# A change to a kernel

A Trainium2 kernel in Tile for eight cores. Each change is traced through the code before it is run; then its result is given, and at the end why.

## The inputs

From the reference program:

~~~python
D_MODEL = 2048
BATCH = 1
SEQ = 512
DEPTH = 1
W_CONV = D_MODEL // 2
CONV_GROUPS = 8
W_MLSTM = D_MODEL - W_CONV
N_HEADS_M = 4
HEAD_DIM_M = W_MLSTM // N_HEADS_M
CONV_WIDTH = 3
CHUNK = 64
D_FF = 5632
LN_EPS = 1e-5
HEAD_NORM_EPS = 1e-6
N_IN = 3 * W_CONV + 4 * W_MLSTM + 2 * N_HEADS_M
kernel_name = "hybrid_shortconv_mlstm_convffn_deepnorm"
_drawn_inputs = setup_float32
def setup_float32(seed: int = 0) -> dict:
    key = jax.random.key(0)
    ks = jax.random.split(key, 16)
    beta = (8 * DEPTH) ** -0.25
    nrm = jax.random.normal
    x = nrm(ks[0], (BATCH, SEQ, D_MODEL), jnp.float32)
    col_scale = jnp.ones((N_IN,), jnp.float32)
    col_scale = col_scale.at[2 * W_CONV:3 * W_CONV].set(beta)
    col_scale = col_scale.at[3 * W_CONV + 2 * W_MLSTM:3 * W_CONV + 3 * W_MLSTM].set(beta)
    w_in = nrm(ks[1], (DEPTH, D_MODEL, N_IN), jnp.float32) * (D_MODEL ** -0.5) * col_scale
    b_i = 0.1 * nrm(ks[2], (DEPTH, N_HEADS_M), jnp.float32)
    b_f = jnp.linspace(3.0, 6.0, N_HEADS_M, dtype=jnp.float32) + 0.1 * nrm(ks[3], (DEPTH, N_HEADS_M), jnp.float32)
    b_gates = jnp.concatenate([b_i, b_f], axis=-1)
    w_sc_conv = nrm(ks[4], (DEPTH, CONV_WIDTH, W_CONV), jnp.float32) * (CONV_WIDTH ** -0.5)
    mh_gain = 1.0 + 0.02 * nrm(ks[5], (DEPTH, W_MLSTM), jnp.float32)
    w_out = nrm(ks[6], (DEPTH, D_MODEL, D_MODEL), jnp.float32) * (D_MODEL ** -0.5) * beta
    ln1_g = 1.0 + 0.02 * nrm(ks[7], (DEPTH, D_MODEL), jnp.float32)
    ln1_b = 0.02 * nrm(ks[8], (DEPTH, D_MODEL), jnp.float32)
    w_up = nrm(ks[9], (DEPTH, D_MODEL, 2 * D_FF), jnp.float32) * (D_MODEL ** -0.5)
    w_ffn_conv = nrm(ks[10], (DEPTH, CONV_WIDTH, 2 * D_FF), jnp.float32) * (CONV_WIDTH ** -0.5)
    b_ffn_conv = 0.02 * nrm(ks[11], (DEPTH, 2 * D_FF), jnp.float32)
    w_down = nrm(ks[12], (DEPTH, D_FF, D_MODEL), jnp.float32) * (D_FF ** -0.5) * beta
    ln2_g = 1.0 + 0.02 * nrm(ks[13], (DEPTH, D_MODEL), jnp.float32)
    ln2_b = 0.02 * nrm(ks[14], (DEPTH, D_MODEL), jnp.float32)
    return {"x": x, "w_in": w_in, "b_gates": b_gates, "w_sc_conv": w_sc_conv,
            "mh_gain": mh_gain, "w_out": w_out, "ln1_g": ln1_g, "ln1_b": ln1_b,
            "w_up": w_up, "w_ffn_conv": w_ffn_conv, "b_ffn_conv": b_ffn_conv,
            "w_down": w_down, "ln2_g": ln2_g, "ln2_b": ln2_b}
def setup_float32(seed=0):
    import zlib
    import numpy as np
    out = dict(_drawn_inputs(seed))
    spreads = {}
    factors = {'mh_gain': 21.367,
     'ln1_g': 2.709,
     'ln1_b': 2.721,
     'b_ffn_conv': 6.774,
     'ln2_g': 7.7,
     'ln2_b': 7.74}
    for name, (base, spread) in spreads.items():
        noise = np.random.default_rng([zlib.crc32(name.encode()), seed]).standard_normal(out[name].shape)
        drawn = base * np.exp(spread * noise) if base else spread * noise
        out[name] = __import__('jax').numpy.asarray(drawn.astype(out[name].dtype))
    for name, factor in factors.items():
        out[name] = (out[name] * factor).astype(out[name].dtype)
    return out
def setup_inputs():
    return {k: jnp.asarray(v).astype(jnp.bfloat16) for k, v in setup_float32(0).items()}
~~~

## The kernel

This version passes the check below. Lines that stand in the diff are not repeated here, as marked.

~~~python
from concourse import bass, mybir
from concourse.libnrt import (
    PhysicalAddress,
    TRN2_NUM_CORES_PER_NODE,
    get_dma_mask_from_physical,
    logical_to_physical_core_id,
)
S = 512
D = 2048
FF = 5632
ALPHA = 2.0 ** 0.25
LN_EPS = 1e-5
HN_EPS = 1e-6
GROUPS = [list(range(8))]
# ... lines 15 to 28 stand in the diff
    for lg, p in enumerate(phys):
        q = phys[lg ^ 1]
        out[p] = (q, get_dma_mask_from_physical(p, q))
    return out
def kernel(tc, ins, outs):
    nc = tc.nc
    bf = mybir.dt.bfloat16
    f32 = mybir.dt.float32
    A = mybir.ActivationFunctionType
    M = mybir.AluOpType
    E = mybir.EngineType
    ds = bass.ds
    pid = nc.partition_id()
    x, w_in, w_up, w_dn, w_out = ins["x"], ins["w_in"], ins["w_up"], ins["w_down"], ins["w_out"]
    same = _partners(0) == _partners(1)
    ctxs = []
    def enter(c):
        v = c.__enter__()
        ctxs.append(c)
        return v
    P = enter(tc.sbuf_pool(name="per", bufs=1))
    PS = enter(tc.psum_pool(name="ps", bufs=6))
    PT = enter(tc.psum_pool(name="pt", bufs=2))
    def mm_tile():
        return PS.tile([128, 512], f32, name="mm", tag="mm")
    CA = 256
    wua = P.tile([128, 2, 8, 2, CA], bf, name="wua")
    wub = P.tile([128, 2, 8, 2, 704 - CA], bf, name="wub")
    wuh = P.tile([128, 2, 8, 2, 64], bf, name="wuh")
    zg = [P.tile([128, 8, S], bf, name=f"zg{j}") for j in range(2)]
    prm = P.tile([128, 128], bf, name="prm")
    prb = P.tile([64, 128], bf, name="prb")
    pe_ = P.tile([128, 36], f32, name="pe_")
    pf = P.tile([128, 44], f32, name="pf")
    gb = P.tile([128, 16, 2], bf, name="gb")
    own = P.tile([128, 2, 2], f32, name="own")
    idb = P.tile([128, 128], bf, name="idb")
    idf = P.tile([128, 128], f32, name="idf")
    onesf = P.tile([128, 128], f32, name="onesf")
    triu = P.tile([128, 128], f32, name="triu")
    mhalf = P.tile([128, 4], f32, name="mhalf")
    l2g = P.tile([128, 256], bf, name="l2g")
    l2b = P.tile([128, 256], bf, name="l2b")
    zb = P.tile([128, 2, S], bf, name="zb")
    x1a = P.tile([128, 2, S], bf, name="x1a")
    rbc = P.tile([128, S], f32, name="rbc")
    nbc = P.tile([128, S], f32, name="nbc")
    GB = P.tile([128, 11, 2], f32, name="GB")
    stg = P.tile([128, 8, 8], f32, name="stg")
    junk = P.tile([1, 4], f32, name="junk")
    early_cm = tc.sbuf_pool(name="early", bufs=1)
# ... lines 80 to 102 stand in the diff
                            fill=0.0, base=0, channel_multiplier=-1)
    nc.gpsimd.affine_select(out=triu[:], in_=onesf[:], pattern=[[1, 128]], compare_op=M.is_ge,
                            fill=0.0, base=0, channel_multiplier=-1)
    bgt = P.tile([128, 8], bf, name="bgt")
    bg = P.tile([128, 2], f32, name="bg")
    nc.scalar.dma_start(out=bgt[:], in_=ins["b_gates"][0:1, :].broadcast_to([128, 8]))
    nc.scalar.dma_start(out=prb[0:3, :], in_=ins["w_sc_conv"][0])
# ... lines 110 to 119 stand in the diff
    nc.scalar.activation(junk[:, 0:1], junk[:, 0:1], A.Softplus)
    q = nc.gpsimd
    wfc, bfc = ins["w_ffn_conv"], ins["b_ffn_conv"]
    nc.vector.tensor_copy(idb[:], idf[:])
# ... lines 124 to 182 stand in the diff
    nF = W.tile([128, 4], f32, name="nF", bufs=1)
    dga = W.tile([128, 4, 128], f32, name="dga", bufs=1)
    Mb = W.tile([128, S], f32, name="Mb", bufs=1)
    nc.scalar.activation(sp_[:], gs[:, :, ds(head + 4, 1)].rearrange("p b o -> p (b o)"), A.Softplus, scale=-1.0, bias=bg[:, 1:2])
# ... lines 187 to 197 stand in the diff
        nc.vector.scalar_tensor_tensor(acol[:], gs[:, :, ds(head, 1)].rearrange("p b o -> p (b o)"), bg[:, 0:1], Fp[:],
                                       op0=M.add, op1=M.add)
# ... lines 200 to 206 stand in the diff
            nc.tensor.matmul(abp[:, b * 128:(b + 1) * 128], lhsT=onesf[:], rhs=dga[:, b, :], start=True, stop=True)
        nc.vector.tensor_tensor_scan(Mb[:], abp[:], dga[:].rearrange("p b c -> p (b c)"), 0.0, op0=M.max, op1=M.bypass)
    ptp = PT.tile([128, 36], bf, name="tp", tag="tp")
# ... lines 210 to 219 stand in the diff
        Dm = W.tile([128, n], f32, name=f"Dm{b}", bufs=1)
        nc.scalar.activation(Dm[:, 0:n], Mb[:, b * 128:S], A.Exp, bias=acol[:, b:b + 1], scale=-1.0)
        nc.gpsimd.affine_select(out=Dm[:, 0:128], in_=Dm[:, 0:128], pattern=[[1, 128]], compare_op=M.is_ge,
                                fill=0.0, base=0, channel_multiplier=-1)
        Dms.append(Dm)
    mx = W.tile([128, 4, 128], f32, name="mx", tag="fa", bufs=3)
# ... lines 226 to 285 stand in the diff
            for s in range(b + 1):
                nc.tensor.matmul(npz.rearrange("p (h e) -> p h e", h=2), lhsT=ST[s][:, (b - s) * 128:(b - s + 1) * 128],
                                 rhs=vall[:, :, s, :], start=(s == 0), stop=(s == b))
# ... lines 289 to 299 stand in the diff
    nc.vector.reciprocal(dn_[:, 1], dn_[:, 0])
    nc.vector.tensor_tensor(dn_[:, 2], mv[:, :, 1], dn_[:, 1], op=M.mult)
    nc.vector.tensor_tensor(dn_[:, 2], dn_[:, 2], dn_[:, 1], op=M.mult)
    nc.vector.tensor_scalar(dn_[:, 2], dn_[:, 2], HN_EPS, None, op0=M.add)
    nc.gpsimd.tensor_tensor(dn_[:, 3], dn_[:, 2], mhalf[:], op=M.pow)
    nc.vector.tensor_tensor(dn_[:, 3], dn_[:, 3], dn_[:, 1], op=M.mult)
    for b in range(4):
        nc.vector.tensor_scalar(hn[:, b, :], nps[b // 2][:, (b % 2) * 256:(b % 2) * 256 + 128], mv[:, b, 0:1],
                                dn_[:, 3, b:b + 1], op0=M.subtract, op1=M.mult)
    htp = PT.tile([128, S], bf, name="tp", tag="tp")
# ... lines 310 to 317 stand in the diff
        for r in range(8):
            nc.tensor.matmul(zp[j][:], lhsT=wo[:, 8 * half + r, j * 128:(j + 1) * 128], rhs=src[:, r, :],
                             start=(half == 0 and r == 0), stop=(half == 1 and r == 7))
    def w_mm(out, i, j, r, rhs, start, stop):
        if i < 10:
            c = (i // 2) * 128
            w = wua[:, j, r, i % 2, c:c + 128] if c < CA else wub[:, j, r, i % 2, c - CA:c - CA + 128]
            nc.tensor.matmul(out, lhsT=w, rhs=rhs, start=start, stop=stop)
        else:
            nc.tensor.matmul(out, lhsT=wuh[:, j, r].rearrange("p h c -> p (h c)"), rhs=rhs, start=start, stop=stop)
    gbp = PS.tile([128, 11, 2], f32, name="mm", tag="mm")
    gbw = mm_tile()
# ... lines 330 to 336 stand in the diff
    hgs = W.tile([128, S], f32, name="hgs", tag="fa", bufs=3)
# ... lines 338 to 350 stand in the diff
    zs = [W.tile([128, S], bf, name=f"zs{j}", bufs=1) for j in range(2)]
    sq = [W.tile([128, S], bf, name=f"sq{j}", bufs=1) for j in range(2)]
# ... lines 353 to 360 stand in the diff
    load_up(wub, CA, 704 - CA, 1, 1)
    for _ in range(4):
        nc.tensor.matmul(gbw[:], lhsT=wo[:, 0, 0:128], rhs=ycv[:, 0, :], start=True, stop=True)
    for b in range(4):
        for o in range(2):
            for j in range(2):
                src = sq[j][:] if o else zb[:, j, :]
                nc.tensor.matmul(stp[:, b, o:o + 1], lhsT=src[:, b * 128:(b + 1) * 128], rhs=onesb[:],
# ... lines 369 to 376 stand in the diff
    L_cm = tc.sbuf_pool(name="late", bufs=1)
    L = L_cm.__enter__()
    w2_cm = tc.sbuf_pool(name="wk2", bufs=2)
    W = w2_cm.__enter__()
    hg = [L.tile([128, 8, S], bf, name=f"hg{i}") for i in range(5)]
    wd = L.tile([128, 8, 5, 256], bf, name="wd")
    wdh = L.tile([128, 4, 256], bf, name="wdh")
    hh = L.tile([128, 8, S], bf, name="hh")
    st2g = L.tile([128, 4, 8, 6], f32, name="st2g")
    yog = [L.tile([128, 8, 256], bf, name=f"yog{b}") for b in range(4)]
    cc_cm = tc.collective(replica_groups=GROUPS,
                          shared_outs=[t[:] for t in hg] + [hh[0:64], st2g[:]] + [t[:] for t in yog], sems=14)
    wdr = w_dn[0].rearrange("(r f) c -> f r c", r=8)
    for h in range(2):
        nc.sync.dma_start(out=wdh[64 * h:64 * h + 64], in_=wdr[640:704].rearrange("f (r h) c -> f h r c", h=2)[:, h])
    for j in range(5):
        for r in range(0, 8, 4):
            nc.sync.dma_start(out=wd[:, r:r + 4, j, :], in_=wdr[j * 128:(j + 1) * 128, r:r + 4])
    ups = {}
    gq = [(gi, j, r) for gi in (10, 5, 4, 7, 6, 9, 8) for j in range(2) for r in range(8)]
    def up_mm(i, js=(0, 1), ng=0):
        for j in js:
            for r in range(8):
                w_mm(ups[i][:], i, j, r, zg[j][:, r, :], j == 0 and r == 0, j == 1 and r == 7)
# ... lines 401 to 411 stand in the diff
    mu = W.tile([128, 4], f32, name="mu", bufs=1)
    v1 = W.tile([128, 4], f32, name="v1", bufs=1)
    v2 = W.tile([128, 4], f32, name="v2", bufs=1)
    rs = W.tile([128, 4, 2], f32, name="rs", bufs=1)
    nc.vector.tensor_scalar(mu[:], tot[:, :, 0], 1.0 / D, None, op0=M.mult)
    nc.vector.tensor_tensor(v1[:], mu[:], mu[:], op=M.mult)
    nc.vector.scalar_tensor_tensor(v2[:], tot[:, :, 1], 1.0 / D, v1[:], op0=M.mult, op1=M.subtract)
    nc.vector.tensor_scalar(v2[:], v2[:], 0.0, LN_EPS, op0=M.max, op1=M.add)
    nc.gpsimd.tensor_tensor(rs[:, :, 0], v2[:], mhalf[:], op=M.pow)
    nc.vector.scalar_tensor_tensor(rs[:, :, 1], mu[:], -1.0, rs[:, :, 0], op0=M.mult, op1=M.mult)
    dgs = {}
    for o in range(2):
        for b in range(4):
            dg = W.tile([128, 128], f32, name="dg", bufs=8)
            nc.vector.tensor_scalar(dg[:], idf[:], rs[:, b, o:o + 1], None, op0=M.mult)
            dgs[b, o] = dg
    up_mm(1, (1,))
    for o, t in ((0, rbc), (1, nbc)):
        bp = PT.tile([128, S], f32, name="tp", tag="tp")
        for b in range(4):
            nc.tensor.matmul(bp[:, b * 128:(b + 1) * 128], lhsT=onesf[:], rhs=dgs[b, o][:], start=True, stop=True)
        nc.scalar.copy(t[:], bp[:])
    cc = cc_cm.__enter__()
    sems = cc.sems
    ub = [L.tile([128, S + 2], bf, name=f"u{i}") for i in range(3)]
    for u in ub:
        nc.gpsimd.memset(u[:, 0:2], 0.0)
    accs = {}
    nbs = {}
    us = {}
    cnt = [0]
    def tap(i):
        return [pf[:, t * 5 + i // 2 + 15 * (i % 2):][:, 0:1] if i < 10 else pf[:, 30 + t:31 + t] for t in range(3)]
    def nbias(i):
        nb = W.tile([128, S], bf, name="nb", bufs=3)
        nc.gpsimd.tensor_scalar(nb[:], nbc[:], GB[:, i, 0:1], GB[:, i, 1:2], op0=M.mult, op1=M.add)
        nbs[i] = nb
    def s1(i):
        tt = W.tile([128, S], bf, name="tt")
        nc.vector.tensor_tensor(tt[:], ups[i][:], rbc[:], op=M.mult)
        u = ub[cnt[0] % 3]
        cnt[0] += 1
        nc.vector.tensor_tensor(u[:, 2:S + 2], tt[:], nbs[i][:], op=M.add)
        bc = pf[:, 33 + 5 * (i % 2) + i // 2:][:, 0:1] if i < 10 else pf[:, 43:44]
        a0 = W.tile([128, S], bf, name="a0")
        nc.scalar.activation(a0[:], u[:, 2:S + 2], A.Identity, scale=tap(i)[2], bias=bc)
        b1 = W.tile([128, S], bf, name="b1")
        nc.scalar.activation(b1[:], u[:, 1:S + 1], A.Copy, scale=tap(i)[1])
        us[i] = (u, a0, b1)
    def s3(i):
        u, a0, b1 = us[i]
        a1 = W.tile([128, S], bf, name="a1")
        nc.vector.tensor_tensor(a1[:], b1[:], a0[:], op=M.add)
        a2 = W.tile([128, S], bf, name="a2", bufs=4)
        nc.vector.scalar_tensor_tensor(a2[:], u[:, 0:S], tap(i)[0], a1[:], op0=M.mult, op1=M.add)
        accs[i] = a2
    sgs = {}
    def g1(i):
        sg = W.tile([128, S], bf, name="sg")
        if i == 10:
            nc.scalar.activation(sg[0:64, :], accs[10][64:128, :], A.Silu)
        else:
            nc.scalar.activation(sg[:], accs[i][:], A.Silu)
        sgs[i] = sg
    def g2(i):
        h = W.tile([128, S], bf, name="h")
        if i == 10:
            nc.vector.tensor_tensor(h[0:64, :], sgs[i][0:64, :], accs[10][0:64, :], op=M.mult)
            cc.remote_dma_broadcast_einops(hh[0:64], h[0:64, :], remote_sem=sems[5], repeat="R p f -> S p R f")
            cc.wait_inc(sems[5], 16, acquire=[hh[0:64]])
            hv = hh[:].rearrange("p (r h) f -> p h r f", h=2)
            nc.sync.dma_start(out=hv[64:128, 0], in_=hv[0:64, 1])
        else:
            jt = i // 2
            nc.vector.tensor_tensor(h[:], sgs[i][:], accs[i - 1][:], op=M.mult)
            cc.remote_dma_broadcast_einops(hg[jt][:], h[:], remote_sem=sems[jt], repeat="R p f -> S p R f")
            cc.wait_inc(sems[jt], 16, acquire=[hg[jt][:]])
    xt = [W.tile([128, S], f32, name=f"xt{j}", bufs=1) for j in range(2)]
    rq = []
    for j in range(2):
        rq += [lambda j=j: nc.gpsimd.tensor_tensor(xt[j][:], zb[:, j, :], rbc[:], op=M.mult),
               lambda j=j: nc.gpsimd.tensor_tensor(xt[j][:], xt[j][:], nbc[:], op=M.add),
               lambda j=j: nc.gpsimd.tensor_scalar(xt[j][:], xt[j][:], own[:, 0, j:j + 1], own[:, 1, j:j + 1], op0=M.mult, op1=M.add),
               lambda j=j: nc.gpsimd.tensor_scalar(x1a[:, j, :], xt[j][:], ALPHA, None, op0=M.mult)]
    for j in range(2):
        nc.vector.tensor_copy(wuh[:, j], wub[:, j, :, :, 640 - CA:704 - CA])
    seq = (1, 0, 3, 2, 10, 5, 4, 7, 6, 9, 8)
    nbias(1)
    nbias(0)
    def tail_(i):
        s3(i)
        if i % 2 or i == 10:
            g1(i)
        elif i % 2 == 0:
            g2(i + 1)
    for n_, i in enumerate(seq):
        prev = seq[n_ - 1] if n_ else None
        if 0 < n_ < 4:
            up_mm(i, (1,), 5)
            if n_ == 3:
                nc.scalar.copy(GB[:, 4:11, :], gbp[:, 4:11, :])
        elif n_ >= 4:
            ups[i] = mm_tile()
            up_mm(i)
        s1(i)
        for m_ in {2: (), 3: (4, 5)}.get(n_, (n_ + 2,)):
            if m_ < len(seq):
                nbias(seq[m_])
        if prev is not None and prev != 9:
            tail_(prev)
        if prev == 5:
            g2(10)
        for _ in range(2):
            if n_ >= 3 and rq:
                rq.pop(0)()
        if i == 9:
            tail_(9)
    tail_(8)
    dps = [mm_tile() for _ in range(4)]
    def dn_res(b):
        for j in range(2):
            nc.tensor.matmul(dps[b][:, j * 128:(j + 1) * 128], lhsT=x1a[:, j, b * 128:(b + 1) * 128], rhs=idb[:],
                             start=False, stop=False)
    def dn(b, jt, last=False):
        for r in range(8):
            if jt == 5:
                if r % 2 == 0:
                    nc.tensor.matmul(dps[b][:, 0:256], lhsT=hh[:, r, b * 128:(b + 1) * 128], rhs=wdh[:, r // 2, :],
                                     start=False, stop=False)
            else:
                nc.tensor.matmul(dps[b][:, 0:256], lhsT=hg[jt][:, r, b * 128:(b + 1) * 128], rhs=wd[:, r, jt, :],
                                 start=(jt == 0 and r == 0), stop=(last and r == 7))
    def fin_a(b):
        bs = W.tile([128, 6], f32, name="bs2")
        nc.vector.bn_stats(bs[:], dps[b][:, 0:256])
        cc.remote_dma_broadcast_einops(st2g[:, b], bs[:], remote_sem=sems[6 + b], repeat="R p f -> S p R f")
        cc.wait_inc(sems[6 + b], 16, acquire=[st2g[:, b]])
    def fin_b(b):
        mv = W.tile([128, 2], f32, name="mv2")
        nc.vector.bn_aggr(mv[:], st2g[:, b].rearrange("p r c -> p (r c)"))
        v = W.tile([128, 1], f32, name="v3")
        nc.vector.tensor_scalar(v[:], mv[:, 1:2], LN_EPS, None, op0=M.add)
        nc.gpsimd.tensor_tensor(v[:], v[:], mhalf[:, 0:1], op=M.pow)
        y = W.tile([128, 256], f32, name="yo1")
        nc.vector.scalar_tensor_tensor(y[:], dps[b][:, 0:256], mv[:, 0:1], l2g[:], op0=M.subtract, op1=M.mult)
        yo = W.tile([128, 256], bf, name="yo")
# ... lines 558 to 566 stand in the diff
        for jt in (5, 1, 2, 3):
            dn(b, jt)
    dn(0, 4, True)
    fin_a(0)
    dn(1, 4, True)
    fin_a(1)
    fin_b(0)
    fin_b(1)
    for b in (2, 3):
        dn(b, 0)
        dn_res(b)
        for jt in (5, 1, 2, 3):
            dn(b, jt)
        dn(b, 4, True)
        fin_a(b)
        fin_b(b)
    cc_cm.__exit__(None, None, None)
    w2_cm.__exit__(None, None, None)
    L_cm.__exit__(None, None, None)
    for c in reversed(ctxs):
        c.__exit__(None, None, None)
~~~

## The check

Each version is built for the chip and then run in the instruction-level simulator with its race detector on. The run must end, and the outputs must be finite and agree with the reference within bounds. A version can fail by a data race, a semaphore race, a deadlock, NaN or inf, wrong values, a read of memory that it has not written, or a refusal by the build. The simulator fills memory that was never written with NaN and refuses most reads of bytes that still belong to an earlier tile. Tile gives a tile its slot at its first write; tiles of one tag take their slots in the order in which the code first writes them, while other ready work may be reordered; a deadlock over slots is found when the kernel is built.

## Change 1, to the kernel above

~~~diff
--- before.py
+++ after.py
@@ -15,14 +15,19 @@
 NODE = TRN2_NUM_CORES_PER_NODE
 def input_shard_spec():
     c = ("core_a", "core_b", "hbm")
+    p = ("hbm", "core_a", "core_b")
     return {
-        "w_out": (None, None, c),
-        "w_down": (None, None, c),
+        "x": (None, None, "hbm"),
+        "w_in": (None, "hbm", None),
+        "w_out": (None, None, p),
+        "w_down": (None, None, p),
         "w_sc_conv": (None, None, c),
         "mh_gain": (None, c),
-        "ln2_g": (None, c),
-        "ln2_b": (None, c),
+        "ln2_g": (None, p),
+        "ln2_b": (None, p),
     }
+def _col(r):
+    return 4 * (r % 2) + r // 2
 def _partners(node_id_4):
     phys = [logical_to_physical_core_id(lg, node_id_4, trn_type="TRN2") for lg in range(NODE)]
     out = {}
@@ -80,23 +85,38 @@
     EP = early_cm.__enter__()
     w1_cm = tc.sbuf_pool(name="wk1", bufs=2)
     W = w1_cm.__enter__()
-    xT = EP.tile([128, 16, S], bf, name="xT")
+    xT = EP.tile([128, 8, S], bf, name="xT")
     wo = EP.tile([128, 16, 256], bf, name="wo")
     ycv = EP.tile([128, 8, S], bf, name="ycv")
     yml = EP.tile([128, 8, S], bf, name="yml")
-    mqk = EP.tile([128, 2, S], bf, name="mqk")
-    pqk = EP.tile([128, 2, S], bf, name="pqk")
+    sqk = EP.tile([128, 4, S], bf, name="sqk")
+    rqk = EP.tile([128, 4, S], bf, name="rqk")
+    mqk = EP.tile([128, 4, S], bf, name="mqk")
+    sgt = EP.tile([128, 4, 8], f32, name="sgt")
+    rgt = EP.tile([128, 4, 8], f32, name="rgt")
+    sv = EP.tile([128, 2, S], bf, name="sv")
+    rv = EP.tile([128, 2, S], bf, name="rv")
+    sc = EP.tile([128, 2, 2, S], bf, name="sc")
+    rc = EP.tile([128, 2, S], bf, name="rc")
+    sb_ = EP.tile([128, 2, S], bf, name="sb_")
+    rb = EP.tile([128, S], bf, name="rb")
+    so = EP.tile([128, 2, S], bf, name="so")
+    ro = EP.tile([128, S], bf, name="ro")
     vall = EP.tile([128, 2, 4, 128], bf, name="vall")
     onesb = EP.tile([128, 1], bf, name="onesb")
-    win = EP.tile([128, 16, 7, 128], bf, name="win")
-    wg = EP.tile([128, 16, 8], bf, name="wg")
+    win = EP.tile([128, 8, 7, 256], bf, name="win")
+    wg = EP.tile([128, 8, 8], bf, name="wg")
     warm = EP.tile([128, S], bf, name="warm")
     head = pid // 2
+    par = pid % 2
     enter(tc.manual_schedule())
     nc.vector.memset(warm[:], 0.0)
     wir = w_in[0, :, 0:7168].rearrange("(k p) (j c) -> p k j c", p=128, j=7)
     def load_win(k0, kn, j, e=nc.sync):
-        e.dma_start(out=win[:, k0:k0 + kn, j, :], in_=wir[:, k0:k0 + kn, j, ds(pid * 128, 128)])
+        e.dma_start(out=win[:, k0:k0 + kn, j, :], in_=wir[:, k0:k0 + kn, j, ds(head * 256, 256)])
+    for k in range(8):
+        nc.sync.dma_start_transpose(out=xT[:, k, :], in_=x[0, :, k * 128:(k + 1) * 128])
+        nc.scalar.dma_start(out=win[:, k, 3:6, :], in_=wir[:, k, 3:6, ds(head * 256, 256)])
     nc.gpsimd.dma_start(out=wg[:], in_=w_in[0, :, 7168:7176].rearrange("(k p) c -> p k c", p=128))
     nc.vector.memset(onesf[:], 1.0)
     nc.gpsimd.affine_select(out=idf[:], in_=onesf[:], pattern=[[1, 128]], compare_op=M.is_equal,
@@ -110,10 +130,9 @@
     nc.scalar.dma_start(out=prb[3:4, :], in_=ins["mh_gain"][0:1, :])
     nc.scalar.dma_start(out=prb[4:20, :], in_=ins["ln1_g"][0].rearrange("(j c) -> j c", c=128))
     nc.scalar.dma_start(out=prb[20:36, :], in_=ins["ln1_b"][0].rearrange("(j c) -> j c", c=128))
-    for c in range(4):
-        for k in range(4 * c, 4 * c + 4):
-            nc.sync.dma_start_transpose(out=xT[:, k, :], in_=x[0, :, k * 128:(k + 1) * 128])
-            nc.gpsimd.dma_start(out=win[:, k, 2:6, :], in_=wir[:, k, 2:6, ds(pid * 128, 128)])
+    for j in (2, 1):
+        for k in range(0, 8, 2):
+            load_win(k, 2, j, nc.gpsimd)
     nc.vector.memset(mhalf[:], -0.5)
     nc.vector.memset(onesb[:], 1.0)
     nc.vector.memset(junk[:], 0.0)
@@ -124,59 +143,79 @@
     wt = PS.tile([128, S], f32, name="mm", tag="mm")
     for _ in range(6):
         nc.tensor.matmul(wt[:], lhsT=warm[:, 0:128], rhs=warm[:], start=True, stop=True)
-    for j in (1, 0, 6):
-        for c in range(2):
-            load_win(8 * c, 8, j)
+    for j in (0, 6):
+        for k in range(0, 8, 2):
+            load_win(k, 2, j)
     wor = w_out[0].rearrange("(k p) c -> p k c", p=128)
-    for k in range(0, 16, 4):
-        nc.sync.dma_start(out=wo[:, k:k + 4, :], in_=wor[:, k:k + 4, :])
-    wur = w_up[0].rearrange("(r j p) f -> p j r f", j=2, p=128)
+    for k in range(0, 16, 2):
+        nc.sync.dma_start(out=wo[:, k:k + 2, :], in_=wor[:, k:k + 2, :])
+    wur = w_up[0].rearrange("(h r j p) f -> p j r h f", h=2, r=4, j=2, p=128)
     def load_up(t, c0, cn, j, st_):
         for r in range(0, 8, st_):
             for h, base in ((0, 0), (1, FF)):
-                nc.sync.dma_start(out=t[:, j, r:r + st_, h, :],
-                                  in_=wur[:, j, r:r + st_, ds(pid * 704 + base + c0, cn)])
+                src = wur[:, j, r // 2, :, :] if st_ == 2 else wur[:, j, r // 2, r % 2:r % 2 + 1, :]
+                nc.sync.dma_start(out=t[:, j, r:r + st_, h, :], in_=src[:, :, ds(pid * 704 + base + c0, cn)])
     load_up(wua, 0, CA, 0, 2)
     load_up(wua, 0, CA, 1, 2)
     load_up(wub, CA, 704 - CA, 0, 1)
     cc_cm = tc.collective(replica_groups=GROUPS,
-                          shared_outs=[ycv[:], yml[:], zg[0][:], zg[1][:], pqk[:], vall[:], stg[:]], sems=7)
-    qp, kp, vp, chp = mm_tile(), mm_tile(), mm_tile(), mm_tile()
+                          shared_outs=[ycv[:], yml[:], zg[0][:], zg[1][:], stg[:], rgt[:], rqk[:], rv[:], rc[:], rb[:], ro[:]], sems=11)
+    g1t = [mm_tile() for _ in range(6)]
     gp = PT.tile([128, 4, 8], f32, name="tp", tag="tp")
-    nc.tensor.matmul(gp[:].rearrange("p b c -> p (b c)"), lhsT=warm[:, 0:128], rhs=warm[:, 0:32], start=True, stop=False)
-    for k in range(16):
-        for t, j in ((qp, 3), (kp, 4), (vp, 5), (chp, 2)):
-            nc.tensor.matmul(t[:], lhsT=win[:, k, j, :], rhs=xT[:, k, :], start=(k == 0), stop=(k == 15))
+    def p1(i, k):
+        j, h = 3 + i // 2, i % 2
+        nc.tensor.matmul(g1t[i][:], lhsT=win[:, k, j, h * 128:(h + 1) * 128], rhs=xT[:, k, :], start=(k == 0), stop=(k == 7))
+    def p1g(k):
         for b in range(4):
             nc.tensor.matmul(gp[:, b, :], lhsT=xT[:, k, b * 128:(b + 1) * 128], rhs=wg[:, k, :],
-                             start=False, stop=(k == 15 and b == 3))
-    vT = W.tile([128, S], bf, name="vT", bufs=1)
-    gs = W.tile([128, 4, 8], f32, name="gs", bufs=1)
-    nc.scalar.mul(mqk[:, 0, :], qp[:], 1.0 / 16.0)
-    nc.vector.tensor_copy(vT[:], vp[:])
-    nc.vector.tensor_copy(bg[:, 0:1], bgt[:, ds(head, 1)])
-    nc.vector.tensor_scalar(bg[:, 1:2], bgt[:, ds(head + 4, 1)], -1.0, None, op0=M.mult)
-    nc.vector.tensor_copy(gs[:], gp[:])
-    nc.scalar.copy(mqk[:, 1, :], kp[:])
+                             start=False, stop=(k == 7 and b == 3))
+    nc.tensor.matmul(gp[:].rearrange("p b c -> p (b c)"), lhsT=warm[:, 0:128], rhs=warm[:, 0:32], start=True, stop=False)
+    KM = 5
+    for k in range(KM):
+        for i in range(6):
+            p1(i, k)
+        if k > 0:
+            p1g(k - 1)
+    for k in range(KM, 8):
+        p1(0, k)
+    for k in range(KM - 1, 8):
+        p1g(k)
+    for i in range(1, 6):
+        for k in range(KM, 8):
+            p1(i, k)
+    nc.vector.tensor_copy(sgt[:], gp[:])
+    nc.scalar.mul(sqk[:, 0, :], g1t[0][:], 1.0 / 16.0)
+    nc.scalar.mul(sqk[:, 1, :], g1t[1][:], 1.0 / 16.0)
+    nc.vector.tensor_copy(sqk[:, 2, :], g1t[2][:])
+    nc.vector.tensor_copy(sqk[:, 3, :], g1t[3][:])
+    nc.scalar.copy(sv[:, 0, :], g1t[4][:])
     def proj(j, mids={}):
-        t = mm_tile()
+        ts = [mm_tile(), mm_tile()]
         for k in range(16):
             if k in mids:
                 mids[k]()
-            nc.tensor.matmul(t[:], lhsT=win[:, k, j, :], rhs=xT[:, k, :], start=(k == 0), stop=(k == 15))
-        return t
-    xdone = W.tile([128, 16], bf, name="xdone", bufs=1)
+            nc.tensor.matmul(ts[k // 8][:], lhsT=win[:, k % 8, j, (k // 8) * 128:(k // 8) * 128 + 128], rhs=xT[:, k % 8, :],
+                             start=(k % 8 == 0), stop=(k % 8 == 7))
+        return ts
+    xdone = W.tile([128, 8], bf, name="xdone", bufs=1)
     nc.gpsimd.tensor_copy(xdone[:], xT[:, :, 0])
     cc = cc_cm.__enter__()
     sems = cc.sems
     npeer = bin(_partners(0)[0][1]).count("1")
-    def pair_send(dst_ap, src_ap, sem):
+    def pair_send(dst_ap, src, sem):
         for arm in tc.SwitchCoreId([E.Pool], n=NODE if same else 4 * NODE):
             dst, mask = _partners(arm.node_id_4 & 1)[arm.pa.phys]
             pa = PhysicalAddress.from_phys(dst)
-            cc.remote_dma(dst_ap, src_ap, remote_sem=sem, pid=pa.pnc, routing_id=pa.rid, dma_engine_mask=mask)
+            cc.remote_dma(dst_ap, src(1 - arm.logical % 2), remote_sem=sem, pid=pa.pnc, routing_id=pa.rid, dma_engine_mask=mask)
         cc.wait_inc(sem, npeer, acquire=[dst_ap])
-    pair_send(pqk[:], mqk[:], sems[0])
+    pair_send(rgt[:], lambda h: sgt[:], sems[0])
+    gs = W.tile([128, 4, 8], f32, name="gs", bufs=1)
+    nc.vector.tensor_copy(bg[:, 0:1], bgt[:, ds(head, 1)])
+    nc.vector.tensor_scalar(bg[:, 1:2], bgt[:, ds(head + 4, 1)], -1.0, None, op0=M.mult)
+    nc.vector.tensor_tensor(gs[:], sgt[:], rgt[:], op=M.add)
+    nc.vector.tensor_copy(sv[:, 1, :], g1t[5][:])
+    pair_send(rqk[:], lambda h: sqk[:], sems[1])
+    pair_send(rv[:], lambda h: sv[:], sems[2])
     sp_ = W.tile([128, 4], f32, name="sp_", bufs=1)
     pre = W.tile([128, 4], f32, name="pre", bufs=1)
     acol = W.tile([128, 4], f32, name="acol", bufs=1)
@@ -187,11 +226,9 @@
     nc.scalar.activation(junk[:, 0:1], junk[:, 0:1], A.Exp)
     nc.vector.memset(pre[:, 0:1], 0.0)
     nc.vector.tensor_tensor_scan(pre[:, 1:4], sp_[:, 0:3], sp_[:, 0:3], 0.0, op0=M.add, op1=M.bypass)
-    vtp = PT.tile([128, S], bf, name="tp", tag="tp")
     Fp = PT.tile([128, 4], f32, name="tp", tag="tp")
-    def mid_v():
-        for b in range(4):
-            nc.tensor.transpose(vtp[:, b * 128:(b + 1) * 128], vT[:, b * 128:(b + 1) * 128], idb[:])
+    vtp = PT.tile([128, 2, S], bf, name="tp", tag="tp")
+    vT = W.tile([128, 2, S], bf, name="vT", bufs=1)
     def mid_F():
         nc.tensor.matmul(Fp[:], lhsT=triu[:], rhs=sp_[:], start=True, stop=False)
         nc.tensor.matmul(Fp[:], lhsT=onesf[:], rhs=pre[:], start=False, stop=True)
@@ -200,7 +237,17 @@
         for b in range(4):
             nc.vector.tensor_scalar(dga[:, b, :], idf[:], acol[:, b:b + 1], None, op0=M.mult)
         nc.vector.tensor_copy(nF[:], Fp[:])
-        nc.vector.tensor_copy(vall[:, 0], vtp[:].rearrange("p (b e) -> p b e", b=4))
+        nc.vector.tensor_tensor(mqk[:], sqk[:], rqk[:], op=M.add)
+        nc.vector.tensor_tensor(vT[:, 0:1], sv[:, ds(par, 1)], rv[:, ds(par, 1)], op=M.add)
+        nc.vector.tensor_tensor(vT[:, 1:2], sv[:, ds(1 - par, 1)], rv[:, ds(1 - par, 1)], op=M.add)
+    def mid_v():
+        for h in range(2):
+            for b in range(4):
+                nc.tensor.transpose(vtp[:, h, b * 128:(b + 1) * 128], vT[:, h, b * 128:(b + 1) * 128], idb[:])
+        nc.vector.tensor_copy(vall[:], vtp[:].rearrange("p h (b e) -> p h b e", b=4))
+    chp = proj(2, {12: mid_F})
+    for h in range(2):
+        nc.scalar.copy(sc[:, h, 0, :], chp[h][:])
     abp = mm_tile()
     def mid_ab():
         for b in range(4):
@@ -210,10 +257,9 @@
     def mid_p():
         nc.tensor.transpose(ptp[:], prb[0:36, :], idb[0:36, 0:36])
         nc.scalar.copy(pe_[:], ptp[:])
-    cc_sb = W.tile([128, S], bf, name="ccsb", bufs=1)
-    nc.scalar.copy(cc_sb[:], chp[:])
-    ccp = proj(1, {4: mid_v, 6: mid_F, 12: mid_p, 13: mid_ab})
-    pair_send(vall[:, 1], vall[:, 0], sems[6])
+    ccp = proj(1, {0: mid_p, 4: mid_ab, 12: mid_v})
+    for h in range(2):
+        nc.scalar.copy(sc[:, h, 1, :], ccp[h][:])
     Dms = []
     for b in range(4):
         n = S - 128 * b
@@ -226,60 +272,26 @@
     emn = W.tile([128, 4], f32, name="emn", bufs=1)
     nc.gpsimd.tensor_tensor(mx[:], Mb[:].rearrange("p (b c) -> p b c", b=4), idf[:].unsqueeze(1).to_broadcast([128, 4, 128]), op=M.mult)
     nc.gpsimd.tensor_copy(gb[:].rearrange("p k two -> p two k"), pe_[:, 4:36].rearrange("p (two k) -> p two k", two=2))
-    nc.gpsimd.tensor_copy(own[:, 0, :], pe_[:, ds(4 + 2 * pid, 2)])
-    nc.gpsimd.tensor_copy(own[:, 1, :], pe_[:, ds(20 + 2 * pid, 2)])
+    nc.gpsimd.tensor_copy(own[:, 0, :], pe_[:, ds(4 + 8 * par + 2 * head, 2)])
+    nc.gpsimd.tensor_copy(own[:, 1, :], pe_[:, ds(20 + 8 * par + 2 * head, 2)])
     ch = W.tile([128, S + 2], bf, name="ch", bufs=1)
     nc.gpsimd.memset(ch[:, 0:2], 0.0)
+    xo = W.tile([128, 2, S], bf, name="xo", bufs=1)
+    nc.gpsimd.tensor_copy(xo[:], xT[:, ds(head * 2, 2), :])
+    xg = W.tile([128, 2, S], f32, name="xg", bufs=1)
+    for j in range(2):
+        nc.gpsimd.tensor_scalar(xg[:, j, :], xo[:, j, :], own[:, 0, j:j + 1], ALPHA, op0=M.mult, op1=M.mult)
+    pair_send(rc[:], lambda h: sc[:, h], sems[3])
     sps = [mm_tile(), mm_tile(), mm_tile()]
     spo = [sps[0][:, 0:512], sps[1][:, 0:384], sps[2][:, 0:256], sps[2][:, 256:384]]
     def mid_sc():
       for b in range(4):
-        nc.tensor.matmul(spo[b], lhsT=mqk[:, 1, b * 128:(b + 1) * 128], rhs=mqk[:, 0, b * 128:S], start=True, stop=False)
-        nc.tensor.matmul(spo[b], lhsT=pqk[:, 1, b * 128:(b + 1) * 128], rhs=pqk[:, 0, b * 128:S], start=False, stop=True)
-    nc.vector.tensor_tensor(ch[:, 2:S + 2], ccp[:], cc_sb[:], op=M.mult)
-    cbp = proj(0, {12: mid_sc})
-    t0 = W.tile([128, S], f32, name="t0", tag="fa", bufs=3)
-    t1 = W.tile([128, S], f32, name="t1", tag="fa", bufs=3)
-    nc.scalar.activation(t0[:], ch[:, 2:S + 2], A.Copy, scale=pe_[:, 2:3])
-    ST = []
-    for b in range(4):
-        n = S - 128 * b
-        st = W.tile([128, n], bf, name=f"st{b}", bufs=1)
-        nc.vector.tensor_tensor(st[:, 0:n], spo[b], Dms[b][:, 0:n], op=M.mult)
-        ST.append(st)
-    nc.vector.scalar_tensor_tensor(t1[:], ch[:, 1:S + 1], pe_[:, 1:2], t0[:], op0=M.mult, op1=M.add)
-    nc.vector.scalar_tensor_tensor(t0[:], ch[:, 0:S], pe_[:, 0:1], t1[:], op0=M.mult, op1=M.add)
-    xo = W.tile([128, 2, S], bf, name="xo", bufs=1)
-    nc.gpsimd.tensor_copy(xo[:], xT[:, ds(pid * 2, 2), :])
-    xg = W.tile([128, 2, S], f32, name="xg", bufs=1)
-    for j in range(2):
-        nc.gpsimd.tensor_scalar(xg[:, j, :], xo[:, j, :], own[:, 0, j:j + 1], ALPHA, op0=M.mult, op1=M.mult)
-    ymine = W.tile([128, S], bf, name="ymine", bufs=1)
-    nc.vector.tensor_tensor(ymine[:], cbp[:], t0[:], op=M.mult)
-    cc.remote_dma_broadcast_einops(ycv[:], ymine[:], remote_sem=sems[1], repeat="R p f -> S p R f")
-    cc.wait_inc(sems[1], 16, acquire=[ycv[:]])
-    nc.gpsimd.memset(prm[:], 0.0)
-    q = nc.gpsimd
-    for h, base in ((0, 0), (1, FF)):
-        for t in range(3):
-            q.dma_start(out=prm[h * 15 + t * 5:h * 15 + t * 5 + 5, :],
-                        in_=wfc[0, t, ds(pid * 704 + base, 640)].rearrange("(j c) -> j c", c=128))
-        q.dma_start(out=prm[30:33, h * 64:h * 64 + 64], in_=wfc[0, :, ds(pid * 704 + base + 640, 64)])
-        q.dma_start(out=prm[33 + 5 * h:38 + 5 * h, :],
-                    in_=bfc[0, ds(pid * 704 + base, 640)].rearrange("(j c) -> j c", c=128))
-        q.dma_start(out=prm[43:44, h * 64:h * 64 + 64], in_=bfc[0:1, ds(pid * 704 + base + 640, 64)])
-    q.dma_start(out=l2g[:], in_=ins["ln2_g"][0:1, :].broadcast_to([128, 256]))
-    q.dma_start(out=l2b[:], in_=ins["ln2_b"][0:1, :].broadcast_to([128, 256]))
-    mc = W.tile([128, 4], f32, name="mc", bufs=1)
-    nc.vector.tensor_reduce(mc[:], mx[:], axis=mybir.AxisListType.X, op=M.add)
-    nc.vector.tensor_tensor(mc[:], nF[:], mc[:], op=M.subtract)
-    nc.scalar.activation(emn[:], mc[:], A.Exp)
-    hg2 = W.tile([128, 1], f32, name="hg2", bufs=1)
-    nc.vector.tensor_scalar(hg2[:], pe_[:, 3:4], 0.5, None, op0=M.mult)
+        for h in range(2):
+            nc.tensor.matmul(spo[b], lhsT=mqk[:, 2 + h, b * 128:(b + 1) * 128], rhs=mqk[:, h, b * 128:S], start=(h == 0), stop=(h == 1))
     hn = W.tile([128, 4, 128], bf, name="hn", bufs=1)
     dnp = PT.tile([128, 4], f32, name="tp", tag="tp")
-    nps = [mm_tile(), mm_tile()]
     mv = W.tile([128, 4, 2], f32, name="mv", bufs=1)
+    nps = []
     def mid_num():
         for b in range(4):
             npz = nps[b // 2][:, (b % 2) * 256:(b % 2) * 256 + 256]
@@ -289,11 +301,49 @@
             for s in range(b + 1):
                 nc.tensor.matmul(dnp[:, b:b + 1], lhsT=ST[s][:, (b - s) * 128:(b - s + 1) * 128], rhs=onesb[:],
                                  start=(s == 0), stop=(s == b))
-    op_ = proj(6, {8: mid_num})
+    mid_sc()
+    ST = []
+    for b in range(4):
+        n = S - 128 * b
+        st = W.tile([128, n], bf, name=f"st{b}", bufs=1)
+        nc.vector.tensor_tensor(st[:, 0:n], spo[b], Dms[b][:, 0:n], op=M.mult)
+        ST.append(st)
+    cbp = proj(0)
+    for h in range(2):
+        nc.scalar.copy(sb_[:, h, :], cbp[h][:])
+    pair_send(rb[:], lambda h: sb_[:, h], sems[4])
+    chc = W.tile([128, 2, S], bf, name="chc", bufs=1)
+    nc.vector.tensor_tensor(chc[:], sc[:, ds(par, 1)].rearrange("p o a s -> p (o a) s"), rc[:], op=M.add)
+    nc.vector.tensor_tensor(ch[:, 2:S + 2], chc[:, 0, :], chc[:, 1, :], op=M.mult)
+    t0 = W.tile([128, S], f32, name="t0", tag="fa", bufs=3)
+    t1 = W.tile([128, S], f32, name="t1", tag="fa", bufs=3)
+    nc.scalar.activation(t0[:], ch[:, 2:S + 2], A.Copy, scale=pe_[:, 2:3])
+    nc.vector.scalar_tensor_tensor(t1[:], ch[:, 1:S + 1], pe_[:, 1:2], t0[:], op0=M.mult, op1=M.add)
+    nc.vector.scalar_tensor_tensor(t0[:], ch[:, 0:S], pe_[:, 0:1], t1[:], op0=M.mult, op1=M.add)
+    mc = W.tile([128, 4], f32, name="mc", bufs=1)
+    nc.vector.tensor_reduce(mc[:], mx[:], axis=mybir.AxisListType.X, op=M.add)
+    nc.vector.tensor_tensor(mc[:], nF[:], mc[:], op=M.subtract)
+    nc.scalar.activation(emn[:], mc[:], A.Exp)
+    hg2 = W.tile([128, 1], f32, name="hg2", bufs=1)
+    nc.vector.tensor_scalar(hg2[:], pe_[:, 3:4], 0.5, None, op0=M.mult)
+    op_ = [mm_tile(), mm_tile()]
+    nps += [mm_tile(), mm_tile()]
+    mid_num()
     for b in range(4):
         bs = W.tile([128, 6], f32, name="bs")
         nc.vector.bn_stats(bs[:], nps[b // 2][:, (b % 2) * 256:(b % 2) * 256 + 256])
         nc.vector.bn_aggr(mv[:, b, :], bs[:])
+    ymine = W.tile([128, S], bf, name="ymine", bufs=1)
+    cbs = W.tile([128, S], bf, name="cbs", bufs=1)
+    nc.vector.tensor_tensor(cbs[:], sb_[:, ds(par, 1)].rearrange("p o s -> p (o s)"), rb[:], op=M.add)
+    nc.vector.tensor_tensor(ymine[:], cbs[:], t0[:], op=M.mult)
+    cc.remote_dma_broadcast_einops(ycv[:], ymine[:], remote_sem=sems[5], repeat="R p f -> S p R f")
+    cc.wait_inc(sems[5], 16, acquire=[ycv[:]])
+    for k in range(16):
+        nc.tensor.matmul(op_[k // 8][:], lhsT=win[:, k % 8, 6, (k // 8) * 128:(k // 8) * 128 + 128], rhs=xT[:, k % 8, :],
+                         start=(k % 8 == 0), stop=(k % 8 == 7))
+    for h in range(2):
+        nc.scalar.copy(so[:, h, :], op_[h][:])
     dn_ = W.tile([128, 4, 4], f32, name="dn", bufs=1)
     nc.vector.scalar_tensor_tensor(dn_[:, 1], dnp[:], -1.0, emn[:], op0=M.mult, op1=M.max)
     nc.vector.tensor_tensor(dn_[:, 0], dnp[:], dn_[:, 1], op=M.max)
@@ -310,8 +360,11 @@
     def mid_h():
         for b in range(4):
             nc.tensor.transpose(htp[:, b * 128:(b + 1) * 128], hn[:, b, :], idb[:])
+    pair_send(ro[:], lambda h: so[:, h], sems[6])
+    os_ = W.tile([128, S], bf, name="os_", bufs=1)
+    nc.vector.tensor_tensor(os_[:], so[:, ds(par, 1)].rearrange("p o s -> p (o s)"), ro[:], op=M.add)
     th = W.tile([128, S], f32, name="th", tag="fa", bufs=3)
-    nc.scalar.activation(th[:], op_[:], A.Tanh, scale=0.5)
+    nc.scalar.activation(th[:], os_[:], A.Tanh, scale=0.5)
     nc.scalar.activation(junk[:, 1:2], junk[:, 1:2], A.Silu)
     zp = [mm_tile(), mm_tile()]
     def zmm(j, half, src):
@@ -330,7 +383,7 @@
     def gb_mm(i, js=(0, 1)):
         for j in js:
             for r in range(8):
-                w_mm(gbp[:, i, :], i, j, r, gb[:, 2 * r + j, :], j == 0 and r == 0, j == 1 and r == 7)
+                w_mm(gbp[:, i, :], i, j, r, gb[:, 2 * _col(r) + j, :], j == 0 and r == 0, j == 1 and r == 7)
     gb_mm(0)
     zmm(0, 0, ycv)
     mid_h()
@@ -338,13 +391,22 @@
     nc.vector.tensor_scalar(hgs[:], htp[:], hg2[:], None, op0=M.mult)
     ymm = W.tile([128, S], bf, name="ymm", bufs=1)
     nc.vector.scalar_tensor_tensor(ymm[:], th[:], 1.0, hgs[:], op0=M.add, op1=M.mult)
-    cc.remote_dma_broadcast_einops(yml[:], ymm[:], remote_sem=sems[2], repeat="R p f -> S p R f")
-    cc.wait_inc(sems[2], 16, acquire=[yml[:]])
+    cc.remote_dma_broadcast_einops(yml[:], ymm[:], remote_sem=sems[7], repeat="R p f -> S p R f")
+    cc.wait_inc(sems[7], 16, acquire=[yml[:]])
+    nc.gpsimd.memset(prm[:], 0.0)
+    q = nc.gpsimd
+    for h, base in ((0, 0), (1, FF)):
+        for t in range(3):
+            q.dma_start(out=prm[h * 15 + t * 5:h * 15 + t * 5 + 5, :],
+                        in_=wfc[0, t, ds(pid * 704 + base, 640)].rearrange("(j c) -> j c", c=128))
+        q.dma_start(out=prm[30:33, h * 64:h * 64 + 64], in_=wfc[0, :, ds(pid * 704 + base + 640, 64)])
+        q.dma_start(out=prm[33 + 5 * h:38 + 5 * h, :],
+                    in_=bfc[0, ds(pid * 704 + base, 640)].rearrange("(j c) -> j c", c=128))
+        q.dma_start(out=prm[43:44, h * 64:h * 64 + 64], in_=bfc[0:1, ds(pid * 704 + base + 640, 64)])
+    q.dma_start(out=l2g[:], in_=ins["ln2_g"][0:1, :].broadcast_to([128, 256]))
+    q.dma_start(out=l2b[:], in_=ins["ln2_b"][0:1, :].broadcast_to([128, 256]))
     zmm(1, 0, ycv)
     gb_mm(1)
-    ptq = PT.tile([128, 44], bf, name="tp", tag="tp")
-    nc.tensor.transpose(ptq[:], prm[0:44, :], idb[0:44, 0:44])
-    nc.scalar.copy(pf[:], ptq[:])
     gb_mm(2)
     gb_mm(3)
     stp = PT.tile([128, 4, 2], f32, name="tp", tag="tp")
@@ -353,8 +415,8 @@
     for j in range(2):
         zmm(j, 1, yml)
         nc.vector.scalar_tensor_tensor(zs[j][:], zp[j][:], own[:, 0, j:j + 1], xg[:, j, :], op0=M.mult, op1=M.add)
-        cc.remote_dma_broadcast_einops(zg[j][:], zs[j][:], remote_sem=sems[3 + j], repeat="R p f -> S p R f")
-        cc.wait_inc(sems[3 + j], 16, acquire=[zg[j][:]])
+        cc.remote_dma_broadcast_einops(zg[j][:], zs[j][:], remote_sem=sems[8 + j], repeat="R p f -> S p R f")
+        cc.wait_inc(sems[8 + j], 16, acquire=[zg[j][:]])
         nc.vector.scalar_tensor_tensor(zb[:, j, :], xo[:, j, :], ALPHA, zp[j][:], op0=M.mult, op1=M.add)
         nc.scalar.activation(sq[j][:], zb[:, j, :], A.Square)
     nc.vector.memset(wub[:, 1, 0, :, 0:1], 0.0)
@@ -369,8 +431,8 @@
                                  start=(j == 0), stop=(j == 1))
     sts = W.tile([128, 8], f32, name="sts", bufs=1)
     nc.vector.tensor_copy(sts[:], stp[:].rearrange("p b o -> p (b o)"))
-    cc.remote_dma_broadcast_einops(stg[:], sts[:], remote_sem=sems[5], repeat="R p f -> S p R f")
-    cc.wait_inc(sems[5], 16, acquire=[stg[:]])
+    cc.remote_dma_broadcast_einops(stg[:], sts[:], remote_sem=sems[10], repeat="R p f -> S p R f")
+    cc.wait_inc(sems[10], 16, acquire=[stg[:]])
     cc_cm.__exit__(None, None, None)
     w1_cm.__exit__(None, None, None)
     early_cm.__exit__(None, None, None)
@@ -401,11 +463,14 @@
                 for _ in range(ng):
                     if gq:
                         gi, gj, gr = gq.pop(0)
-                        w_mm(gbp[:, gi, :], gi, gj, gr, gb[:, 2 * gr + gj, :], gj == 0 and gr == 0, gj == 1 and gr == 7)
+                        w_mm(gbp[:, gi, :], gi, gj, gr, gb[:, 2 * _col(gr) + gj, :], gj == 0 and gr == 0, gj == 1 and gr == 7)
     for i in (1, 0, 3, 2):
         ups[i] = mm_tile()
         up_mm(i, (0,))
     nc.scalar.copy(GB[:, 0:4, :], gbp[:, 0:4, :])
+    ptq = PT.tile([128, 44], bf, name="tp", tag="tp")
+    nc.tensor.transpose(ptq[:], prm[0:44, :], idb[0:44, 0:44])
+    nc.scalar.copy(pf[:], ptq[:])
     tot = W.tile([128, 4, 2], f32, name="tot", bufs=1)
     nc.vector.tensor_reduce(tot[:].rearrange("p b o -> p (b o)"), stg[:].rearrange("p r c -> p c r"),
                             axis=mybir.AxisListType.X, op=M.add)
@@ -558,9 +623,9 @@
         nc.vector.scalar_tensor_tensor(yo[:], y[:], v[:], l2b[:], op0=M.mult, op1=M.add)
         cc.remote_dma_broadcast_einops(yog[b][:], yo[:], remote_sem=sems[10 + b], repeat="R p f -> S p R f")
         cc.wait_inc(sems[10 + b], 16, acquire=[yog[b][:]])
-        for r in range(0, 8, 4):
-            nc.sync.dma_start(out=outs[0][0, b * 128:(b + 1) * 128, r * 256:(r + 4) * 256].rearrange("p (r c) -> p r c", r=4),
-                              in_=yog[b][:, r:r + 4])
+        for h in range(2):
+            nc.sync.dma_start(out=outs[0][0, b * 128:(b + 1) * 128, h * 1024:(h + 1) * 1024].rearrange("p (r c) -> p r c", r=4),
+                              in_=yog[b][:, h::2])
     for b in (0, 1):
         dn(b, 0)
         dn_res(b)
~~~

### Trace

1. Hunks in order.
- Shard spec: `x` and `w_in` split on `hbm`; `w_out`, `w_down`, `ln2_*` on order `p`; new `_col`.
- Early tiles: `xT` and `win` at 8 k-blocks, `mqk` widened, new `sqk,rqk,sgt,rgt,sv,rv,sc,rc,sb_,rb,so,ro`; `par`; loads moved between queues.
- Projections: six `g1t` in tag "mm", `gp` in "tp"; `proj` returns two tiles.
- `pair_send` takes a source function; `sems=11`; sends of gates, qk, v, then conv, b, o.
- `mid_*` rearranged; `vall` local; scores from `mqk`.
- `own`, `xo`, `gb` indices; `load_up` view; `prm` loads and `ptq` moved later; output columns by half.

2. Sharding. Is the split of K consistent? Axis order `("core_a","core_b","hbm")` already puts `w_sc_conv` at `pid*128`, so hbm = pid%2 = `par`. Then `x` has 1024 columns, `w_in` 1024 rows, and eight k-blocks cover them; local k is global 8*par+k. `wir` takes `ds(head*256, 256)` of each 1024-wide block, at most 768+256. Each product is half the K sum, and the partner (`phys[lg ^ 1]`, same head) holds the other half. Consistent.

3. Which half is sent? Core 5 has par 1, head 2. It sends `src(1 - arm.logical % 2)` = half 0 to core 4, whose par is 0. Core 4 adds `sc[:, ds(par,1)]` (half 0) to `rc`. Half par of head gives columns head*256+par*128 = pid*128, as `w_sc_conv`, `mh_gain` and the row order of `wo` need. `rc[:]` and `sc[:, h]` are both [128,2,512]; `rb` and `ro` match [128,512]. `vT[:,0]` is the own half, so the columns that `hn` reads from `nps` are the own ones, and `bn_stats` spans both.

4. Output columns. Shard `p` gives index 4*par+head = `_col(r)`; core 5 gives 4*1+2 = 6, columns 1536 to 1791. `xo` takes local blocks 2*head and 2*head+1; for core 5 these are global 12 and 13, matching `own` at 4+8+4 = 16, that is block 12. `wur` with `(h r j p)`: core r=5 reads `wur[:, j, 2, 1:2, :]`, row 1024+512+j*128, which is block 12+j. With `st_`=2, r=4 loads h=0,1 for cores 4 and 5. `gb[:, 2*_col(r)+j]` agrees. Output half h takes `yog[b][:, h::2]`, cores h, h+2, h+4, h+6, heads 0 to 3, at h*1024. Every permutation agrees.

5. Accumulation. `p1` runs k=0..4 for all i, then 5..7 for each; `start=(k == 0)` comes once per bank, since each `g1t` is one 2 KiB bank. Is a `gp` step skipped or doubled? The loop at k=1..4 does `p1g(0..3)`, then `range(KM - 1, 8)` does 4..7. Eight steps, stop at k=7, b=3. The four groups share a bank, but a zero matmul with start opens it and the rest have `start=False`, so they add. In `proj`, ts[0] takes k 0..7 and ts[1] k 8..15 with `k % 8`. Closed.

6. "mm" slots, six. First-write order: wt, g1t 0..5, chp 0,1, ccp0, abp (k=4), ccp1 (k=8), sps 0..2, cbp 0,1, nps 0,1, op_ 0,1, gbp, then zp and gbw. g1t[5] needs wt's slot, whose users are earlier matmuls. chp can take the slots of g1t[0],[1], freed by `nc.scalar.mul(sqk...)`. ccp and abp can take those of g1t[2..4], freed by copies that depend on nothing remote. sps[0] can take that of g1t[5], freed by `sv[:, 1, :]` on VectorE behind `gs`, which waits for `rgt`. Does `rgt` wait on PE work after sps? The peer sends `sgt`, a copy of `gp`, at the front of its Pool stream. No cycle. `nps` is written by `mid_num()` before `op_`, although its tiles are made later; each waits for ST or sps reads that come earlier. zp[1] and gbw need slots of nps or op_, freed by the `hn` reads or the `so` copies, which depend only on work emitted before them.

7. "tp" slots, two: gp, Fp, ptp, vtp, dnp, htp, stp, ptq, then the two bp tiles. vtp is made before ptp but first written at k=12 of `proj(1)`, ptp at k=0. ptp takes gp's slot after `sgt`; vtp takes Fp's after `acol` and `nF`; dnp takes ptp's after `pe_`. vtp is 2*512*2 = 2048 bytes, one bank. ptq needs htp's slot, freed by `hgs`. Its source `prm` is in the permanent pool and `pf` is filled before `s1`. No deadlock.

8. Cross-engine cycle? PE stops at k=12 of `proj(2)` for `sp_`, which ACT runs before its `sc` copies; `sp_` needs `gs` and `bg`, both earlier on VectorE. `vT` needs `rv`, whose send needs `sv[:,0]` (ACT) and `sv[:,1]`, both earlier. Pool sends rgt, rqk, rv, rc, rb, ycv, ro, yml in the same order on all cores, and each source depends only on receives earlier in that list: `ymine` on rc and rb, `ymm` on ro. Acyclic.

9. Semaphores. Indices 0 rgt, 1 rqk, 2 rv, 3 rc, 4 rb, 5 ycv, 6 ro, 7 yml, 8 and 9 zg, 10 stg: eleven, each used once. All targets are in `shared_outs`. `vall` left the list and is now a local copy. Each receive buffer is read after its `wait_inc(..., acquire=[dst_ap])`: `gs`, `mqk`, `vT`, `chc`, `cbs`, `os_`. No send source is rewritten afterwards.

10. Transposes against remote writes. The Trainium skill's hang-debugging page says crossbar transposes in flight with remote writes can hang the DMA rings. `xdone` still reads all eight `xT` blocks on Pool before `cc_cm.__enter__()`. All transposes come from `nc.sync`, one stream. What entry does towards peers is not printed; that ordering itself is kept.

11. SBUF, in bytes, small tiles padded to 32. Permanent pool: wua 16384, wub 28672, wuh 4096, zg 16384, zb, x1a, rbc and nbc 8192, small tiles 4256: 77984. Early: xT, wo, ycv, yml 32768; three qk tiles 12288; gates 256; sv, rv 4096; sc 4096; rc, sb_ 4096; rb, ro 2048; so 2048; vall 2048; win 28672; wg, onesb, warm 1184: 93600. Work pool: dga, Mb 4096; Dm 5120; fa 6144; ch 1056; xo 2048; xg 4096; vT, chc 4096; st 2560; hn, ymine, cbs, os_, ymm 5120; zs, sq 4096; small about 600: about 39000. Total about 210600. The Trainium skill's SBUF page gives about 208 KiB usable, 212992. It fits with about 2 KiB spare.

12. Operand legality. The new VectorE adds read SBUF only, from partition 0, so the quadrant warning is not met. PSUM reads are on ACT or VectorE, none on Pool; `xo` and `xg` on Pool are SBUF. `"p o a s -> p (o a) s"` merges a size-1 dim of stride 1024 with 2×512, which is regular. Score banks: b=2 and b=3 share sps[2], and b=3's start clears bits only after b=2 has closed, so its data stay.

13. Tag "fa", three buffers: mx, t0, t1, th, hgs. th and hgs need slots of mx, t0 or t1, whose last reads (the `mc` reduce, `ymine` and the second `scalar_tensor_tensor`) are all emitted earlier. Closed. Partial sums rounded to bf16 before the pair add cost about one further bf16 rounding, as the other activations do.

14. Weighing. No fault found. The riskiest new access is the parity-chosen half in `pair_send`, closed by `1 - arm.logical % 2` against `ds(par, 1)`. What remains is the narrow SBUF margin and the unseen `arm.logical`. The forecast is a pass.

Verdict before the run: it passes the check (chance of passing: 80 in 100).

### Result

The version passed the check.

## Why change 1 passed

A near version read memory that it had not written, or went out of bounds:

~~~text
concourse.bass_interp.WorkerFailure: Worker process crashed during simulation: 3 (exit code 1), 4 (exit code 1), 7 (exit code 1), 8 (exit code 1)
Worker 3 raised RuntimeError: Attempt to read data for psum tensor mm_992 (id: 17) accessed memory that's potentially conflicting with
- mm_266 (line 58, id: 7)
(The other workers' errors are in this exception's `raised`, and on stderr.)
~~~

From that version to this one:

~~~diff
--- before.py
+++ after.py
@@ -302,4 +302,5 @@
                 nc.tensor.matmul(dnp[:, b:b + 1], lhsT=ST[s][:, (b - s) * 128:(b - s + 1) * 128], rhs=onesb[:],
                                  start=(s == 0), stop=(s == b))
+    mid_sc()
     ST = []
     for b in range(4):
@@ -308,5 +309,5 @@
         nc.vector.tensor_tensor(st[:, 0:n], spo[b], Dms[b][:, 0:n], op=M.mult)
         ST.append(st)
-    cbp = proj(0, {0: mid_sc})
+    cbp = proj(0)
     for h in range(2):
         nc.scalar.copy(sb_[:, h, :], cbp[h][:])
~~~

The easiest place to break is where the scores are written, relative to where they are read. `mid_sc` fills `spo[b]`, and the ST loop reads it in `nc.vector.tensor_tensor(st[:, 0:n], spo[b], Dms[b][:, 0:n], op=M.mult)`. This version calls `mid_sc()` just before `ST = []`, so all eight score matmuls precede the four reads, and Tile sees a read after a write.

The near version ran `mid_sc` only from `proj(0, {0: mid_sc})`, through `mids[k]()` at k = 0, after the loop had already been emitted. The multiplies therefore read `sps` before any matmul had written it. Tile gives a tile its slot at its first write, so these reads met bytes of another "mm" tile. The message says a read of `mm_992` conflicts with `mm_266`. It does not name `sps`; likely `mm_992` is one of them, since only the position of `mid_sc` differs. The deciding rule, that a tile must be written in program order before it is read, comes from the code order and is shown by the message.

In the kernel before the change, `cbp = proj(0, {12: mid_sc})` stood ahead of the ST loop and protected it. The same late-fill hazard for `nps` is closed by `nps += [mm_tile(), mm_tile()]` and `mid_num()` before `bn_stats`.

The trace in hindsight. The forecast was right, but no step quotes `mid_sc()` ahead of the ST loop, the line the near version lacked; step 14 named the half chosen in `pair_send` as the riskiest instead. Steps 6 to 8 on slots and order carried most of the pass.

Step 6 holds at "each waits for ST or sps reads", because every matmul that `mid_num` writes into `nps` takes an `ST` tile as `lhsT`. It does not say whose slot `nps[0]` takes: by its own write order `nps[0]` is the 18th tile, six after the 12th, `ccp[1]`, whose reader `nc.scalar.copy(sc[:, h, 1, :], ccp[h][:])` is also emitted earlier. In slots, only `nps[1]` of the two follows an `sps` tile.

The result settles that the space sum of step 11 fits and that `arm.logical` picks the right half. Step 10 rested on the unprinted behaviour of collective entry, and the pass settles nothing about transposes beside remote writes on a chip.

To carry over. When a change moves work into or out of a callback run inside a projection loop, check that the call which writes each PSUM tile is emitted before the first read of that tile, not merely that the function is defined before it.
